# A change to a kernel

A Trainium2 kernel in Tile. Each change is traced through the code before it is run; then its result is given, and at the end why.

## The inputs

From the reference program:

~~~python
D_MODEL = 1024
BATCH = 1
SEQ = 2048
DEPTH = 1
HEAD_DIM = 64
MIX_WIDTH = D_MODEL
ATTN_HEADS = 6
ATTN_KV_HEADS = 2
ATTN_GROUP = ATTN_HEADS // ATTN_KV_HEADS
ATTN_WIDTH = ATTN_HEADS * HEAD_DIM
ATTN_KV_WIDTH = ATTN_KV_HEADS * HEAD_DIM
WINDOW = 128
BLOCK_Q = 128
N_BUCKETS = 32
MAX_EXACT = N_BUCKETS // 2
MAX_DISTANCE = WINDOW
RWKV_HEADS = 6
RWKV_HEAD_DIM = 64
RWKV_WIDTH = RWKV_HEADS * RWKV_HEAD_DIM
D_DECAY_LORA = 32
D_AAA_LORA = 32
D_MV_LORA = 16
D_GATE_LORA = 64
RWKV_SHIFT_COLS = 3 * RWKV_WIDTH + D_DECAY_LORA + D_AAA_LORA + D_GATE_LORA
MEM_TOKENS = 256
MEM_HEADS = 4
MEM_WIDTH = MIX_WIDTH - ATTN_WIDTH - RWKV_WIDTH
IN_BASE = ATTN_WIDTH + 2 * ATTN_KV_WIDTH + RWKV_SHIFT_COLS + MEM_WIDTH
D_FF = 2816
CONV_WIDTH = 3
EPS = 1e-6
GN_EPS = 64e-5
L2_EPS = 1e-12
kernel_name = "hybrid_swa_rwkv7_memory_convffn"
~~~

The reference program's inputs, by name, type and shape:

~~~text
x: float32 [1, 2048, 1024]
mem: float32 [1, 256, 1024]
rel_bias: float32 [32, 6]
mix_norm_g: float32 [1, 1024]
w_in: float32 [1, 1024, 2176]
w_in_vres: float32 [0, 1024, 16]
attn_q_norm: float32 [1, 64]
attn_k_norm: float32 [1, 64]
attn_sinks: float32 [1, 6]
rwkv_mu: float32 [1, 1280]
rwkv_mu_vres: float32 [0, 16]
rwkv_w0: float32 [1, 384]
rwkv_w2: float32 [1, 32, 384]
rwkv_a0: float32 [1, 384]
rwkv_a2: float32 [1, 32, 384]
rwkv_v0: float32 [0, 384]
rwkv_v2: float32 [0, 16, 384]
rwkv_g2: float32 [1, 64, 384]
rwkv_k_k: float32 [1, 384]
rwkv_k_a: float32 [1, 384]
rwkv_r_k: float32 [1, 6, 64]
rwkv_ln_w: float32 [1, 384]
rwkv_ln_b: float32 [1, 384]
mem_norm_g: float32 [1, 1024]
w_mem_kv: float32 [1, 1024, 512]
mem_q_norm: float32 [1, 64]
mem_k_norm: float32 [1, 64]
w_out: float32 [1, 1024, 1024]
ffn_norm_g: float32 [1, 1024]
w_up: float32 [1, 1024, 5632]
conv_w: float32 [1, 3, 5632]
conv_b: float32 [1, 5632]
w_down: float32 [1, 2816, 1024]
~~~

## The kernel

This version passes the check below. Parts that the changes do not touch are left out, as marked.

~~~python
import heapq
import math
import re
from contextlib import ExitStack, contextmanager
import numpy as np
import concourse.bass as bass
from concourse import mybir
F32 = mybir.dt.float32
F32R = mybir.dt.float32r
I32 = mybir.dt.int32
AF = mybir.ActivationFunctionType
ALU = mybir.AluOpType
AX = mybir.AxisListType
PSUM = bass.MemoryType.PSUM
P = 128
SEQ = 2048
D = 1024
KC = D // P
NT = SEQ // P
BLK = 512
NB = SEQ // BLK
TPB = BLK // P
NIN = 17
FF = 2816
NFC = FF // P
HALF = 2 * BLK
STAGES = ((0, 4), (8, 4), (16, 3))
C0 = math.exp(-0.5)
NEG = -1.0e30
CST = {}
# ... lines 31 to 34 left out
CSTW = _off
PPC = {}
# ... lines 37 to 41 left out
PPW = _off
CH_Q, CH_KA, CH_VA, CH_R, CH_K, CH_V, CH_L, CH_M = 0, 3, 4, 5, 8, 11, 14, 15
ORDER = [14, 8, 5, 9, 6, 10, 7, 3, 11, 12, 13, 4, 0, 1, 2, 15, 16]
class View:
    def __init__(self, t, path, shape, box, dt):
        self.t, self.path, self.shape, self.box, self.dt = t, path, tuple(shape), box, dt
    def _to(self, step, shape, box=None, dt=None):
        return View(self.t, self.path + (step,), shape, box or self.box, dt or self.dt)
    def __getitem__(self, idx):
        idx = idx if isinstance(idx, tuple) else (idx,)
        shape, box = [], []
        for d, n in enumerate(self.shape):
            i = idx[d] if d < len(idx) else slice(None)
            if isinstance(i, slice):
                r = range(n)[i]
                shape.append(len(r))
                box.append((r[0], r[-1] + 1))
            else:
                box.append((i, i + 1))
        return self._to(("__getitem__", (idx if len(idx) > 1 else idx[0],), {}), shape, None if self.path else tuple(box))
    def rearrange(self, pat, **kw):
        lhs, rhs = ([g.strip("()").split() for g in re.findall(r"\([^)]*\)|\S+", s)] for s in pat.split("->"))
        size = dict(kw)
        for g, n in zip(lhs, self.shape):
            free = [x for x in g if x not in size]
            for x in free:
                size[x] = n // math.prod(size[y] for y in g if y != x)
        return self._to(("rearrange", (pat,), kw), [math.prod(size[x] for x in g) for g in rhs])
    def bitcast(self, dt):
        return self._to(("bitcast", (dt,), {}), self.shape, dt=dt)
    def unsqueeze(self, i):
        return self._to(("unsqueeze", (i,), {}), self.shape[:i] + (1,) + self.shape[i:])
    def broadcast_to(self, shape):
        return self._to(("broadcast_to", (shape,), {}), shape)
    def ap(self, off, pattern):
        return self._to(("ap", (off, pattern), {}), [n for _, n in pattern])
    def real(self):
        r = self.t.made()
        for f, a, k in self.path:
            r = bass.AP(r.tensor, r.offset + a[0], a[1]) if f == "ap" else getattr(r, f)(*a, **k)
        return r
class Tile_:
    def __init__(self, pool, shape, dt, name, tag, bufs):
        self.pool, self.shape, self.dt, self.name, self.tag, self.bufs = pool, shape, dt, name, tag, bufs
        self.log, self.users, self.obj = [], [], None
    def made(self):
        if self.obj is None:
            kw = {} if self.tag is None else {"tag": self.tag}
            self.obj = self.pool.obj.tile(self.shape, self.dt, name=self.name, bufs=self.bufs, **kw)
        return self.obj
class Pool_:
    def __init__(self, name, bufs, space=None, side=None):
        self.name, self.bufs, self.space, self.side = name, bufs, space, side
        self.rings, self.users, self.obj = {}, [], None
    def tile(self, shape, dt, name, tag=None, bufs=None):
        t = Tile_(self, shape, dt, name, tag, bufs or self.bufs)
        return View(t, (), shape, tuple((0, n) for n in shape), dt)
class Op:
    __slots__ = ("eng", "fn", "a", "k", "dur", "lat", "deps", "succ", "n", "ready", "start", "end", "low", "level", "order", "head", "boost")
class Recorder:
    ENG = ("tensor", "vector", "scalar", "gpsimd", "sync")
    LAT = {"tensor": dict(tensor=0, vector=197, scalar=197, gpsimd=224, sync=200),
# ... lines 104 to 106 left out
    def __init__(self):
        self.ops, self.pools, self.stacks, self.barrier = [], [], {}, {}
        self.boost = 0
        for e in self.ENG:
            setattr(self, e, Engine_(self, e))
    def pool(self, name, bufs, space=None, side=None):
        p = Pool_(name, bufs, space, side)
        self.pools.append(p)
        p.op = self.barrier[space] = self._mark("open", p, [self.barrier[space]] if space in self.barrier else [])
        self.stacks.setdefault((space, side), []).append(p)
        return p
    def close(self, p):
        assert self.stacks[p.space, p.side].pop() is p
        self.barrier[p.space] = self._mark("close", p, [self.barrier[p.space]] + p.users)
    def _mark(self, fn, p, deps):
        o = self._op(None, fn, (p,), {}, 0, 0)
        o.deps, o.order = set(deps), True
        return o
    def _op(self, eng, fn, a, k, dur, lat):
        o = Op()
        o.eng, o.fn, o.a, o.k, o.dur, o.lat, o.order = eng, fn, a, k, dur, lat, False
        o.boost = self.boost
        o.deps, o.n, o.succ, o.head = set(), len(self.ops), [], None
        self.ops.append(o)
        return o
    def add(self, eng, fn, a, k):
        outs = [v for v in (k.get("out"), k.get("accum_out")) if v is not None] or [a[0]]
        ins = [v for v in list(a) + list(k.values()) if isinstance(v, View) and not any(v is w for w in outs)]
        outs = [v for v in outs if isinstance(v, View)]
        dur, lat = cost(eng, fn, a, k)
        o = self._op(eng, fn, a, k, dur, lat)
        for v, w in [(v, False) for v in ins] + [(v, True) for v in outs]:
            t = v.t
            o.deps.add(t.pool.op)
            if not t.users:
                t.pool.rings.setdefault(t.tag or t.name, []).append(t)
            box = v.box if t.pool.space != PSUM else tuple((0, n) for n in t.shape)
            keep = []
            for p, b, pw in t.log:
                if (w or pw) and p is not o and all(x0 < y1 and y0 < x1 for (x0, x1), (y0, y1) in zip(b, box)):
                    o.deps.add(p)
                    if w and all(y0 <= x0 and x1 <= y1 for (x0, x1), (y0, y1) in zip(b, box)):
                        continue
                keep.append((p, b, pw))
            keep.append((o, box, w))
            t.log = keep
            if not t.users or t.users[-1] is not o:
                t.users.append(o)
                t.pool.users.append(o)
        return o
    @contextmanager
    def group(self, whole=False):
        n = len(self.ops)
        yield
        for o in self.ops[n + 1:]:
            o.head = self.ops[n]
            if whole:
                o.head.deps.update(d for d in o.deps if d.n < n)
    def slots(self):
        for p in self.pools:
            for tag, ring in p.rings.items():
                held = []
                for t in ring:
                    if len(held) == t.bufs:
                        q = min(held, key=lambda q: q.users[-1].n)
                        assert q.users[-1].n < t.users[0].n, (p.name, tag, t.name)
                        held.remove(q)
# ... lines 174 to 178 left out
    def delay(self, o, s):
        if o.order or s.order:
            return 0
        return o.lat + 2000 + SLACK if o.lat else self.LAT[o.eng][s.eng]
    def order(self):
        self.slots()
        for o in self.ops:
            for d in o.deps:
                d.succ.append(o)
        best, out = None, self.ops
        for k in range(PASSES):
            follower = {}
            for o in reversed(out):
                o.level = o.dur + max((s.level + self.delay(o, s) for s in o.succ), default=0)
                o.level += o.boost
                if k and o.eng in CHAINED:
                    if o.eng in follower:
                        o.level = max(o.level, o.dur + follower[o.eng].level)
                    follower[o.eng] = o
            for o in self.ops:
                if o.head:
                    o.level = o.head.level
            out = self.run()
            end = max(o.end for o in out)
            if best is None or end < best[0]:
                best = end, out, [(o.start, o.end, o.ready) for o in out]
        for o, (o.start, o.end, o.ready) in zip(*best[1:]):
            pass
        return best[1]
    def run(self):
# ... lines 209 to 215 left out
        def release(o):
            o.ready = 0.0
            for d in o.deps:
# ... lines 219 to 222 left out
                else:
                    t = d.end + (900 + SLACK if d.lat else self.LAT[d.eng][o.eng])
                o.ready = max(o.ready, t)
            if o.eng is None:
                o.start = o.end = o.ready
                out.append(o)
                follow(o)
            else:
                heapq.heappush(soon[o.eng], (o.ready, o.n, o))
        def follow(o):
            for s in o.succ:
                left[s] -= 1
                if left[s] == 0:
                    release(s)
        for o in ops:
            if not o.deps:
                release(o)
        while True:
            best = None
            for e in self.ENG:
# ... lines 243 to 246 left out
                else:
                    continue
                if best is None or t < best[0]:
                    best = (t, e)
            if best is None:
                break
            t, e = best
            while soon[e] and soon[e][0][0] <= t:
                o = heapq.heappop(soon[e])[2]
                heapq.heappush(now[e], (-o.level, o.n, o))
            o = heapq.heappop(now[e])[2]
            if soon[e] and o.dur > 150:
                c = min((c for c in soon[e] if c[0] < t + min(WAIT, o.dur) and c[2].level > o.level), default=None)
                if c:
                    heapq.heappush(now[e], (-o.level, o.n, o))
# ... lines 262 to 264 left out
            if o.lat:
                free[e] = t + (max(o.dur, DMAQ * o.lat) if e == "sync" else o.dur)
                hw = max(hw, t) + 475
                dma = max(dma, hw + 650) + o.lat
                o.end = dma + (500 if e == "gpsimd" else 0)
            else:
                o.end = free[e] = t + o.dur
            out.append(o)
            follow(o)
        assert len(out) == len(ops)
        return out
    def emit(self, tc):
        nc, open_ = tc.nc, {}
        real = lambda v: v.real() if isinstance(v, View) else v
        out = self.out = self.order()
        with tc.manual_schedule():
            for o in out:
                if o.eng is None:
                    p = o.a[0]
                    if o.fn == "open":
                        kw = {k: v for k, v in (("space", p.space), ("side", p.side)) if v is not None}
                        open_[p] = tc.tile_pool(name=p.name, bufs=p.bufs, reuse_waits="tile", **kw)
                        p.obj = open_[p].__enter__()
                    else:
                        open_.pop(p).__exit__(None, None, None)
                else:
                    getattr(getattr(nc, o.eng), o.fn)(*map(real, o.a), **{k: real(v) for k, v in o.k.items()})
        return open_
class Engine_:
    def __init__(self, rec, name):
        self.rec, self.name = rec, name
    def __getattr__(self, fn):
        return lambda *a, **k: self.rec.add(self.name, fn, a, k)
WAIT = 100
SLACK = 1500
WR = 4
WS = 3
WA = 3
WBB = 3
TB = 3
UB = 3
PASSES = 1
BOOST = 0
COL64 = 65
DMAQ = 1
WB = (2, 3)
OPB = 2
CHAINED = ("tensor",)
def cost(eng, fn, a, k):
    out = k["out"] if "out" in k else a[0]
    n = math.prod(out.shape[1:])
    vecs = sum(isinstance(k.get(v), View) for v in ("scalar", "scalar1", "scalar2", "bias", "scale", "accum_out"))
    src = [v for v in (k.get("in_"), k.get("in0"), k.get("in1")) if isinstance(v, View)]
    psum = any(v.t.pool.space == PSUM for v in src + [out] if isinstance(v, View))
    if fn == "dma_start":
        v = out if isinstance(out, View) else k["in_"]
        size = max(4 * math.prod(v.shape), 20000)
        return (1050, size / 360) if eng == "gpsimd" else (60, size / 360)
    if eng == "tensor":
        if fn == "transpose":
            return 109, 0
        m, c = math.prod(a[1].shape[1:]), math.prod(a[2].shape[1:])
        if out.box[0][0] >= 64:
            return COL64, 0
        if a[1].dt == F32R:
            return max(c / 2.4, m / 1.2) + 14, 0
        return 2 * (max(c / 1.2, m / 1.2) + 2), 0
    if fn in ("reduce_max", "reduce_sum"):
        n = math.prod(k["in_"].shape[1:])
    if eng == "gpsimd":
        if k.get("op") == ALU.pow:
            return 300 + 165 * n, 0
        return (150 + 2.1 * n if fn == "tensor_tensor" else 122 + 0.6 * n), 0
    if eng == "scalar":
        return (50 if psum else 93) + 93 * vecs + n / 1.2, 0
    if fn in ("tensor_scalar", "tensor_copy") and not psum:
        n /= 2
    return 62 + 67 * vecs + n / 0.96 + (7 if fn == "tensor_tensor" else 0), 0
class K:
    def __init__(self, ctx, tc, a, out):
        self.ctx, self.tc, self.a, self.out = ctx, tc, a, out
        self.nc = self.rec = Recorder()
    def consts(self):
        nc, tc, a = self.nc, self.tc, self.a
        p = self.rec.pool("const", 1)
        self.cp = p
        c = p.tile([P, CSTW], F32, name="cst")
# ... lines 352 to 354 left out
        pp = p.tile([P, PPW], F32, name="pp")
        nc.sync.dma_start(out=pp, in_=a["pp"])
        self.pp = {n: pp[:, o:o + w] for n, (o, w) in PPC.items()}
        self.ident = self.c["ident"]
        self.mh = self.cp.tile([P, 10], F32, name="mh")
        nc.vector.memset(self.mh, -0.5)
        self.one = self.cp.tile([P, 1], F32, name="one")
        nc.vector.memset(self.one, 1.0)
    def bcast(self, tile, vec, n):
        self.nc.sync.dma_start(out=tile, in_=bass.AP(vec.tensor, 0, [[0, P], [1, n]]))
    def setup(self, p, r):
        nc, a = self.nc, self.a
        v = nc.vector
        self.lnw = p.tile([P, 384], F32, name="lnw")
        self.bcast(self.lnw, a["rwkv_ln_w"], 384)
        self.lnb = p.tile([P, 384], F32, name="lnb")
        self.bcast(self.lnb, a["rwkv_ln_b"], 384)
        self.sink = p.tile([P, 6], F32, name="sink")
        self.bcast(self.sink, a["attn_sinks"], 6)
        self.w2 = p.tile([98, 384], F32R, name="w2")
        self.a2 = p.tile([96, 384], F32R, name="a2")
        self.g2 = [p.tile([P, 384], F32R, name=f"g2{n}") for n in "hl"]
        sel = self.c["sel"]
        for dst, src, n in ((self.w2, a["w2p"], 98), (self.a2, a["a2p"], 96)):
            raw, hi, lo = [r.tile([P, 384], F32R if k else F32, name="uv", bufs=4)[0:n] for k in range(3)]
# ... lines 380 to 384 left out
        raw = r.tile([P, 384], F32, name="uv", bufs=4)
# ... lines 386 to 388 left out
        self.nkk = p.tile([P, 3], F32, name="nkk")
        v.tensor_scalar(out=self.nkk, in0=pp["k_k"], scalar1=-1.0, scalar2=None, op0=ALU.mult)
        self.hka = p.tile([P, 3], F32, name="hka")
        v.tensor_scalar(out=self.hka, in0=pp["k_a"], scalar1=0.5, scalar2=None, op0=ALU.mult)
        self.oka = p.tile([P, 3], F32, name="oka")
        v.tensor_scalar(out=self.oka, in0=pp["k_a"], scalar1=-0.5, scalar2=1.0, op0=ALU.mult, op1=ALU.add)
        self.ha0 = p.tile([P, 3], F32, name="ha0")
        v.tensor_scalar(out=self.ha0, in0=pp["a0"], scalar1=0.5, scalar2=None, op0=ALU.mult)
        self.ga = p.tile([P, 1], F32, name="ga")
        v.scalar_tensor_tensor(out=self.ga, in0=pp["gq"], scalar=0.125, in1=pp["gk"], op0=ALU.mult, op1=ALU.mult)
        self.gm = p.tile([P, 1], F32, name="gm")
        v.scalar_tensor_tensor(out=self.gm, in0=pp["gmq"], scalar=0.125, in1=pp["gmk"], op0=ALU.mult, op1=ALU.mult)
        self.om = p.tile([P, 10], F32, name="om")
        v.tensor_scalar(out=self.om, in0=pp["mu"], scalar1=-1.0, scalar2=1.0, op0=ALU.mult, op1=ALU.add)
        self.carry = [p.tile([P, 10], F32, name=f"carry{n}") for n in range(2)]
        nc.vector.memset(self.carry[0], 0.0)
        self.rsb = p.tile([P, NT, 10], F32, name="rsb")
        self.bon = p.tile([P, NT, 6], F32, name="bon")
    def setup_b(self, p):
        nc = self.nc
        self.S = [p.tile([P, 3, P], F32, name=f"S{i}") for i in range(2)]
        self.ND = [p.tile([P, 3, P], F32, name=f"ND{i}") for i in range(1)]
        self.TD = p.tile([P, 3, P], F32, name="TD")
        self.X = [p.tile([64, 12, 64], F32, name=f"X{i}") for i in range(2)]
        for t in self.S + self.ND + [self.TD] + self.X:
            nc.gpsimd.memset(t, 0.0)
    def bias_table(self, ps, p):
        nc, a, ts = self.nc, self.a, p["t"]
        rb = p["x"].tile([33, 6], F32, name="rb", bufs=1)
        nc.vector.memset(rb[32:33], 1.0)
        nc.sync.dma_start(out=rb[0:32], in_=a["rel_bias"])
        oh = p["r"].tile([33, 384], F32, name="oh", tag="bkt", bufs=4)
        nc.sync.dma_start(out=oh, in_=a["oneh"])
        t = ps.tile([P, 512], F32, name="pb", tag="ip")
        nc.tensor.matmul(t[0:6, 0:384], rb, oh, start=True, stop=True)
        s = p["r"].tile([6, 384], F32, name="bs", tag="bkt", bufs=4)
        nc.vector.tensor_copy(out=s, in_=t[0:6, 0:384])
        d = self.dp.tile([6, 384], F32, name="bias_d")
        nc.sync.dma_start(out=d, in_=s)
        ex = p["r"].tile([P, P], F32, name="ex", tag="bkt", bufs=4)
        nc.sync.dma_start(out=ex, in_=a["exch"])
        yield
        for q in range(3):
            tb = p["r"].tile([P, 2, 256], F32, name="tb", tag="ar", bufs=2)
            nc.sync.dma_start(out=tb, in_=d.ap(2 * q * 384, [[1, P], [384, 2], [1, 256]]))
            t = ps.tile([P, 512], F32, name="pb2", tag="ip")
            nc.tensor.matmul(t, ex, tb.rearrange("p h k -> p (h k)"), start=True, stop=True)
            o = p["r"].tile([P, 512], F32, name="tbo", tag="ar", bufs=2)
            nc.vector.tensor_copy(out=o, in_=t)
            self.later(self.dbias[:, q * 512:(q + 1) * 512], o)
    def split_in(self, raw, hi, lo):
        self.nc.scalar.copy(out=hi, in_=raw)
        self.nc.vector.tensor_tensor(out=lo, in0=raw, in1=hi.bitcast(F32), op=ALU.subtract)
        return hi, lo
    def piece(self, wp, src, q, n=(4, 4), raw=None, pre="w"):
        if raw is None:
            raw = wp.tile([P, 512], F32, name=pre + "raw", bufs=n[0])
        self.nc.sync.dma_start(out=raw, in_=src[:, q * 512:(q + 1) * 512])
        return self.split_in(raw, *(wp.tile([P, 512], F32R, name=pre + k, bufs=n[1]) for k in ("hi", "lo")))
    def weights(self, wp, src, n=(4, 4), pre="w"):
        return [self.piece(wp, src, q, n, None, pre) for q in range(2)]
    def later(self, o, i):
        self.nc.sync.dma_start(out=o, in_=i)
    def rms(self, xt, xp, junk):
        nc = self.nc
        ss = xp.tile([P, 1], F32, name="ss", bufs=4)
        nc.scalar.activation(out=junk, in_=xt, func=AF.Square, accum_out=ss)
        nc.vector.tensor_scalar(out=ss, in0=ss, scalar1=1.0 / D, scalar2=1e-6, op0=ALU.mult, op1=ALU.add)
        rs = xp.tile([P, 1], F32, name="rs", bufs=8)
        nc.gpsimd.tensor_tensor(out=rs, in0=ss, in1=self.mh[:, 0:1], op=ALU.pow)
        return rs
    def x_rms(self, p, src):
        xt = p["x"].tile([P, D], F32, name="xt", bufs=2)
        self.nc.sync.dma_start(out=xt, in_=src)
        return self.rms(xt, p["x"], self.tp.tile([P, D], mybir.dt.bfloat16, name="vt", tag="vt", bufs=1))
    def first(self, p, ps, hh, hl):
        nc = self.nc
        g = p["r"].tile([P, 32, 32], F32, name="g0", tag="nb", bufs=1).rearrange("p a b -> p (a b)")
        self.bcast(g, self.a["mix_norm_g"], D)
        for t in range(TPB):
            xt = (p["x"].tile([P, D], F32, name="xt", bufs=2) if t < 2 else
                  p["r"].tile([P, 12, P], F32, name="x0", tag="gmk", bufs=2)
                  .rearrange("p a b -> p (a b)")[:, 0:D])
            nc.sync.dma_start(out=xt, in_=self.a["x"][t * P:(t + 1) * P])
            rs = self.rms(xt, p["x"], self.tp.tile([P, D], mybir.dt.bfloat16, name="vt", tag="vt", bufs=1))
            nc.vector.scalar_tensor_tensor(out=xt, in0=xt, scalar=rs, in1=g, op0=ALU.mult, op1=ALU.mult)
            for q in range(2):
                tp = ps.tile([P, 512], F32, name="tp", tag="ip")
                for k in range(4):
                    kc = 4 * q + k
                    nc.tensor.transpose(tp[:, k * P:(k + 1) * P], xt[:, kc * P:(kc + 1) * P], self.ident)
                k, c = slice(4 * q, 4 * q + 4), slice(t * P, (t + 1) * P)
                self.split_in(tp.rearrange("p (k t) -> p k t", k=4), hh[:, k, c], hl[:, k, c])
    def x_bcast(self, p, ps, rss):
        n = len(rss) * P
        tp = ps.tile([P, 512], F32, name="tps", tag="ip")
        for t, rs in enumerate(rss):
            self.nc.tensor.transpose(tp[:, t * P:(t + 1) * P], rs.broadcast_to([P, P]), self.ident)
        bc = p["x"].tile([P, BLK], F32, name="xb", bufs=1)[:, :n]
        self.nc.scalar.copy(out=bc, in_=tp[:, :n])
        return bc
    def x_scale(self, p, src, bc, g):
        n = bc.shape[1]
        xk = p["x"].tile([P, BLK], F32, name="xk", bufs=3)[:, :n]
        self.nc.sync.dma_start(out=xk, in_=src)
        self.nc.vector.scalar_tensor_tensor(out=xk, in0=xk, scalar=g, in1=bc, op0=ALU.mult, op1=ALU.mult)
        return xk
    def mm3(self, out, lh, ll, rh, rl, first, last):
        nc = self.nc
        nc.tensor.matmul(out, lh, rh, start=first, stop=False)
        nc.tensor.matmul(out, lh, rl, start=False, stop=False)
        nc.tensor.matmul(out, ll, rh, start=False, stop=last)
    def proj(self, ps, w, hh, hl, tag):
        out = ps.tile([P, 512], F32, name="mm", tag=tag)
        with self.rec.group():
            for kc in range(KC):
                s = slice((kc % 4) * P, (kc % 4 + 1) * P)
                wh, wl = w[kc // 4]
                self.mm3(out, wh[:, s], wl[:, s], hh[:, kc], hl[:, kc], kc == 0, kc == KC - 1)
        return out
    def stats(self, ps, sq, out):
        n = out.shape[1]
        tp = ps.tile([P, 512], F32, name="st", tag="ip")[:, 0:n * P]
        for t in range(n):
            self.nc.tensor.transpose(tp[:, t * P:(t + 1) * P], sq[:, t * P:(t + 1) * P], self.ident)
        self.nc.vector.reduce_sum(out=out, in_=tp.rearrange("p (t h d) -> p t h d", t=n, h=2), axis=AX.X)
    def ones_row(self, p):
        nc = self.nc
        ones = p["t"].tile([2, BLK], F32, name="sh", bufs=2)
        nc.vector.memset(ones, 1.0)
        for q in range(NB):
            nc.sync.dma_start(out=self.dlw[96:98, q * BLK:(q + 1) * BLK], in_=ones)
    def memory(self, p, ps):
        nc, a, ts, rp = self.nc, self.a, p["t"], p["r"]
        dv, rec = nc.vector, self.rec
        rec.boost = BOOST
        hs = []
        for q in range(4):
            raw = (p["x"].tile([P, 2, 256], F32, name="xk", bufs=3) if q < 3 else
                   ts.tile([P, 2, 256], F32, name="mk", tag="raw", bufs=2))
            nc.sync.dma_start(out=raw, in_=a["memT"][2 * q * P:2 * (q + 1) * P].rearrange("(k p) t -> p k t", p=P))
            hs.append([ts.tile([P, 2, 256], F32R, name="m", tag=n[q // 2], bufs=2) for n in (("sh", "ks"), ("kp", "tha"))])
# ... lines 531 to 535 left out
            sq = rp.tile([P, 768], F32, name="mq", tag="ar", bufs=2)[:, 0:512] if q else rp.tile([P, 512], F32, name="ma", tag="bk", bufs=1)
# ... lines 537 to 541 left out
        km, vs = rp.tile([P, 2, 256], F32, name="km", tag="rr", bufs=1), []
        def product(c):
            w = [self.piece(p["w"], a["w_mkv"][c], q, WB, ts.tile([P, 512], F32, name="mw", tag="sq", bufs=2) if c == 1 else None)
                 for q in range(2)]
            o = ps.tile([P, 512], F32, name="mm", tag=("mm", "po")[c % 2])[:, 0:256]
            for kc in range(KC):
                q, k = kc // 2, kc % 2
                s = slice((kc % 4) * P, (kc % 4 + 1) * P)
                self.mm3(o, w[kc // 4][0][:, s], w[kc // 4][1][:, s], hs[q][0][:, k], hs[q][1][:, k],
                         kc == 0, kc == KC - 1)
            return o
        os_ = [product(0), product(1)]
        st = ps.tile([P, 512], F32, name="mst", tag="ip")
# ... lines 555 to 557 left out
        r = rp.tile([P, 2], F32, name="mr", tag="mst0", bufs=1)
        dv.tensor_scalar(out=r, in0=st[:, 0:2], scalar1=1.0 / D, scalar2=1e-6, op0=ALU.mult, op1=ALU.add)
        rs = rp.tile([P, 2], F32, name="ms", tag="mst1", bufs=1)
        nc.gpsimd.tensor_tensor(out=rs, in0=r, in1=self.mh[:, 0:2], op=ALU.pow)
        bc = self.x_bcast(p, ps, [rs[:, t:t + 1] for t in range(2)])
        for c in range(4):
            o = os_[c] if c < 2 else product(c)
            if c > 1:
                vs.append(rp.tile([P, 256], F32, name="mr", tag="bkt", bufs=4))
            dv.tensor_tensor(out=km[:, c] if c < 2 else vs[-1], in0=o, in1=bc, op=ALU.mult)
        rec.boost = 0
        yield
        r2s = []
        for c in range(2):
            sq = rp.tile([P, 256], F32, name="msq", tag="ar", bufs=2)
            nc.scalar.activation(out=sq, in_=km[:, c], func=AF.Square)
            s = rp.tile([P, 2, 2], F32, name="mst", tag=f"mst{c}", bufs=1)
            self.stats(ps, sq, s)
            r2s.append(s)
            tp = ps.tile([P, 512], F32, name="tpm", tag="ip")
            for t in range(2):
                nc.tensor.transpose(tp[:, t * P:(t + 1) * P], vs[c][:, t * P:(t + 1) * P], self.ident)
            v = rp.tile([P, 256], F32, name="mv", tag="bkt", bufs=4)
# ... lines 581 to 589 left out
    def load_kv(self, kv):
        nc = self.nc
        self.bias = kv.tile([P, 6, 256], F32, name="bias")
        nc.sync.dma_start(out=self.bias.rearrange("p h k -> p (h k)"), in_=self.dbias)
        km = kv.tile([P, 2, 2, 2, 256], F32R, name="km")
        for r in range(2):
            nc.sync.dma_start(out=km[64 * r:64 * r + 64].bitcast(F32).rearrange("p a b c k -> p (a b c) k"),
                                in_=self.dkm.rearrange("a b (c d) k -> d (a b c) k", d=64))
        self.km = km
        self.vm = kv.tile([P, 2, 256], F32, name="vm")
        nc.sync.dma_start(out=self.vm, in_=self.dvm)
    def rstd2(self, p, sums, n, mean, sfx=""):
        nc = self.nc
        s = p["t"].tile([P, TPB, 2], F32, name="s2" + sfx, bufs=2)
        if mean:
            nc.vector.tensor_scalar(out=s[:, :n], in0=sums, scalar1=1.0 / 64, scalar2=1e-6, op0=ALU.mult, op1=ALU.add)
        else:
            nc.vector.tensor_scalar(out=s[:, :n], in0=sums, scalar1=1e-24, scalar2=None, op0=ALU.max)
        r = p["t"].tile([P, TPB, 2], F32, name="r2" + sfx, bufs=2)
        nc.gpsimd.tensor_tensor(out=r[:, :n], in0=s[:, :n], in1=self.mh[:, 0:2 * n].rearrange("p (a b) -> p a b", b=2),
                                op=ALU.pow)
        return r
    def rsqrt(self, pool, x, n):
        dv = self.nc.vector
        i = pool.tile([P, n], I32, name="rq_i", bufs=2)
        y = pool.tile([P, n], F32, name="rq_y", bufs=2)
        t = pool.tile([P, n], F32, name="rq_t", bufs=2)
        h = pool.tile([P, n], F32, name="rq_h", bufs=2)
# ... lines 618 to 620 left out
        for _ in range(3):
# ... lines 622 to 625 left out
    def spread(self, p, ps, r2, n):
        nc = self.nc
        w = p["t"].tile([P, TPB, P], F32, name="wide", tag="vt", bufs=1)
        nc.vector.tensor_copy(out=w[:, :n].rearrange("p t (h d) -> p t h d", h=2),
                              in_=r2[:, :n].unsqueeze(3).broadcast_to([P, n, 2, 64]))
        bc = ps.tile([P, 512], F32, name="bc", tag="ip")
        for t in range(n):
            nc.tensor.transpose(bc[:, t * P:(t + 1) * P], w[:, t], self.ident)
        return bc
    def ip(self, p, ps, side, x_done):
# ... lines 636 to 638 left out
        hh = p["h"].tile([P, KC, BLK], F32R, name="hh")
        hl = p["h"].tile([P, KC, BLK], F32R, name="hl")
        def x_trans(b):
            for kc in range(KC):
                xk = self.x_scale(p, a["xT"][kc * P:(kc + 1) * P, b * BLK:(b + 1) * BLK], bcs[b], self.pp["gx"][:, kc:kc + 1])
                self.split_in(xk, hh[:, kc], hl[:, kc])
        bcs, rss = {}, []
        def ahead(g, q):
            if g + 1 < len(seq):
                w.setdefault(g + 1, []).append(self.piece(p["w"], a["w_ip"][seq[g + 1][1]], q, WB))
# ... lines 649 to 679 left out
    def halves(self, pool, x, n=BLK):
        return self.split_in(x, *(pool.tile([P, BLK], F32R, name=s, bufs=1)[:, :n] for s in ("qhi", "qlo")))
    def post(self, b, c, o, p, ps):
        nc, a, dv, ts = self.nc, self.a, self.nc.vector, p["t"]
        t0 = b * TPB
        def store(dst, i, src):
            self.later(dst[t0:t0 + TPB, :, i, :].rearrange("t p c -> p t c"),
                       src.rearrange("p (t c) -> p t c", t=TPB))
        def stat(sq):
            s = ts.tile([P, TPB, 2], F32, name="sx", bufs=3)
            self.stats(ps, sq, s)
            return s
        if CH_R <= c <= CH_L:
# ... lines 693 to 697 left out
            r1 = ts.tile([P, BLK], F32, name="raw", bufs=2)
            nc.scalar.activation(out=r1, in_=o, func=AF.Copy, scale=om)
            nc.scalar.copy(out=new, in_=o[:, BLK - 1:BLK])
            s = ts.tile([P, BLK], F32, name=name, bufs=2)
            dv.scalar_tensor_tensor(out=s[:, 1:], in0=o[:, 0:BLK - 1], scalar=mu, in1=r1[:, 1:], op0=ALU.mult, op1=ALU.add)
            dv.scalar_tensor_tensor(out=s[:, 0:1], in0=old, scalar=mu, in1=r1[:, 0:1], op0=ALU.mult, op1=ALU.add)
        if c == CH_L:
# ... lines 705 to 713 left out
            self.lo = ts.tile([96, BLK], F32R, name="lo3", bufs=1)
# ... lines 715 to 718 left out
        if CH_K <= c < CH_V:
            pa = ps.tile([P, 512], F32, name="pa", tag="ip")
            nc.tensor.matmul(pa, self.a2[:, j * P:(j + 1) * P], self.lo, start=True, stop=True)
            th = ts.tile([P, BLK], F32, name="tha", bufs=2)
            nc.scalar.activation(out=th, in_=pa, func=AF.Tanh, scale=0.5, bias=self.ha0[:, j:j + 1])
            kf = ts.tile([P, BLK], F32, name="kp", bufs=2)
# ... lines 725 to 728 left out
            sq = ts.tile([P, BLK], F32, name="sq", bufs=2)
# ... lines 730 to 738 left out
        elif CH_R <= c < CH_K:
            store(self.drk, j, s)
            rk = ts.tile([P, BLK], F32, name="sq", bufs=2)
# ... lines 742 to 745 left out
        elif c == CH_KA:
            ka = ts.tile([P, BLK], F32, name="sh", bufs=2)
            dv.tensor_copy(out=ka, in_=o)
            sq = ts.tile([P, BLK], F32, name="sq", bufs=2)
# ... lines 750 to 759 left out
        elif CH_V <= c < CH_L or c == CH_VA:
            if c == CH_VA:
                j = 3
                s = ts.tile([P, BLK], F32, name="sh", bufs=2)
                nc.scalar.copy(out=s, in_=o)
            yield
            tp = ps.tile([P, 512], F32, name="tpv", tag="ip")
            for t in range(TPB):
                nc.tensor.transpose(tp[:, t * P:(t + 1) * P], s[:, t * P:(t + 1) * P], self.ident)
            vt = ts.tile([P, BLK], F32, name="vt", tag="vt", bufs=1)
            if j < 3:
                heads = lambda x: x.rearrange("p (t h d) -> p t h d", t=TPB, h=2)
                mean = ts.tile([P, TPB, 2], F32, name="vm", bufs=2)
# ... lines 773 to 776 left out
                bv = ts.tile([P, BLK], F32, name="sh", bufs=2)
# ... lines 778 to 789 left out
        else:
            i = c if c < 3 else c - CH_M + 3
            sq = ts.tile([P, BLK], F32, name="sq", bufs=2)
# ... lines 793 to 804 left out
    def load_a(self, i, p):
        nc, at = self.nc, p["a"]
        q = at.tile([P, 2, 5, P], F32R, name="dq", bufs=1)
        k = at.tile([P, 2, 4, P], F32R, name="ka", bufs=1)
# ... lines 809 to 814 left out
        va = at.tile([P, P], F32, name="va", bufs=2)
        nc.sync.dma_start(out=va, in_=self.dv[i * P:(i + 1) * P, 384:512])
        return q, k, va
    def load_w2(self, i, p, st):
        if i % 2 == 0:
            lw = p["r"].tile([98, 2 * P], F32R, name="lw", bufs=2)
            self.nc.sync.dma_start(out=lw.bitcast(F32), in_=self.dlw[:, i * P:(i + 2) * P])
            for k in range(2):
                st["lw", i + k] = lw[:, k * P:(k + 1) * P]
    def load_r(self, i, p, st):
        nc, rp = self.nc, p["r"]
        rr = rp.tile([P, 12, P], F32, name="rr", bufs=1)
        nc.sync.dma_start(out=rr, in_=self.drk[i])
        st["rr", i] = rr
    def load_c(self, i, p, st):
        nc, rp = self.nc, p["r"]
        uvs = []
        for c in range(2):
            uv = rp.tile([P, 384], F32, name="uv", bufs=4)
            nc.sync.dma_start(out=uv[64:128], in_=self.dv[i * P + 64 * c:i * P + 64 * c + 64, 0:384])
            uvs.append(uv)
        st["uv", i] = uvs
    def load_n(self, i, p, st):
        nc, rp = self.nc, p["r"]
        lgd = rp.tile([P, P], F32R, name="lgd", bufs=1)
        nc.sync.dma_start(out=lgd.bitcast(F32), in_=self.dlg[:, i * P:(i + 1) * P])
        bv = rp.tile([P, 384], F32, name="bv", bufs=1)
        nc.sync.dma_start(out=bv, in_=self.dbv[i * P:(i + 1) * P])
        st["lr", i] = lgd, bv
    def attention(self, p, ps):
        nc, dv, at = self.nc, self.nc.vector, p["a"]
        small = lambda name, n: at.tile([P, n], F32, name=name, bufs=2)
        va = None
        for i in range(NT):
# ... lines 849 to 853 left out
            def logits(out, c, hh, ks, lo):
                for w in range(2):
                    nc.tensor.matmul(out[:, lo:], q[:, hh, c], ks(w), start=w == 0, stop=w == 1,
                                     skip_group_check=True)
            def window(hh):
                lg = at.tile([P, 3, 256], F32, name="lg", bufs=3)
                for js in ((0, 1), (2,)):
                    pl = ps.tile([P, 512], F32, name="pl", tag="ip")
# ... lines 862 to 883 left out
            def values(hh, lg, po):
                for w in ws:
                    tp = ps.tile([P, 512], F32, name="tpa", tag="ip")
                    for j in range(3):
                        nc.tensor.transpose(tp[:, j * P:(j + 1) * P], lg[:, j, w * P:(w + 1) * P], self.ident)
                    pt = at.tile([P, 512], F32, name="pt", bufs=2)
                    nc.scalar.copy(out=pt[:, :384], in_=tp[:, :384])
                    nc.tensor.matmul(po[64 * hh:64 * hh + 64, :384], vts[w][:, 64 * hh:64 * hh + 64], pt[:, :384],
                                     start=w == ws[0], stop=w == 1, skip_group_check=True)
            def memory(j):
                pl = ps.tile([P, 512], F32, name="plm", tag="ip")
# ... lines 895 to 900 left out
                e = at.tile([P, 3, 256], F32, name="em", tag="lg", bufs=3)
# ... lines 902 to 908 left out
            def mem_values(j, e, pm):
                tp = ps.tile([P, 512], F32, name="tpm2", tag="ip")
# ... lines 911 to 914 left out
                pt = at.tile([P, 512], F32, name="ptm", tag="pt", bufs=2)
# ... lines 916 to 922 left out
            def finish(o, n, first):
                cat = at.tile([P, 3, P], F32, name="cat", bufs=1)
                nc.scalar.copy(out=cat[:, :n], in_=o[:, :n * P].rearrange("p (j t) -> p j t", j=n))
                self.later(self.dcat[i][:, first:first + n], cat[:, :n])
# ... lines 927 to 932 left out
            po = ps.tile([P, 512], F32, name="po", tag="po")
# ... lines 934 to 938 left out
            pm = ps.tile([P, 512], F32, name="pm", tag="po")
# ... lines 940 to 943 left out
    def rwkv_front(self, i, p, ps, st):
# ... lines 945 to 948 left out
        pz = ps.tile([P, 512], F32, name="pz", tag="f")
        nc.tensor.matmul(pz[:, :384], lw, self.w2, start=True, stop=True)
        sg = rp.tile([P, 384], F32, name="sg", tag="ysq", bufs=1)
        nc.scalar.activation(out=sg, in_=pz[:, :384], func=AF.Tanh, scale=0.5)
        dv.tensor_scalar(out=sg, in0=sg, scalar1=0.5, scalar2=0.5, op0=ALU.mult, op1=ALU.add)
        pc = ps.tile([P, 512], F32, name="pc", tag="f")
        for j in range(3):
            nc.tensor.matmul(pc[:, j * 130:(j + 1) * 130], sg[:, j * P:(j + 1) * P], self.c["tri"], start=True, stop=True)
        ep = rp.tile([P, 3, 2, 65], F32, name="ep", bufs=1)
        em = rp.tile([P, 3, 2, 65], F32, name="em_", bufs=1)
# ... lines 959 to 961 left out
        gam = rp.tile([P, 2, 3], F32, name="gam", bufs=5)
        f["gam"] = gam
        el = rp.tile([P, 3], F32, name="el", bufs=3)
# ... lines 965 to 971 left out
    def rwkv_front_g(self, i, f, p, ps, st):
# ... lines 973 to 976 left out
        f["ar"] = ar = rp.tile([P, 3, 2, 2, 64], F32, name="ar", bufs=2)
        bk = rp.tile([P, 3, 2, 2, 64], F32, name="bk", bufs=1)
# ... lines 979 to 985 left out
        f["gm"] = gm = rp.tile([P, 12, P], F32, name="gmk", bufs=2)
        mk = self.c["mask"].unsqueeze(1).broadcast_to([P, 3, P])
        for c in range(2):
            gv = gm[:, 6 * c:6 * c + 6].rearrange("p (j h) t -> p h j t", h=2)
            pgs = [ps.tile([P, 512], F32, name="pg", tag="f") for _ in range(2)]
# ... lines 991 to 999 left out
        for c in range(2):
            bkt = rp.tile([P, 384], F32, name="bkt", bufs=4)
            f["bkt"].append(bkt)
            tp = ps.tile([P, 512], F32, name="tpb", tag="f")
# ... lines 1004 to 1006 left out
        nbd = self.dp.tile([24, 1024], F32, name=f"nbd{i}")
# ... lines 1008 to 1010 left out
        nb = rp.tile([96, 32, 32], F32, name="nb", bufs=1)
# ... lines 1012 to 1016 left out
        x = rp.tile([96, 8, 32], F32, name="xinv", bufs=2)
        nc.scalar.copy(out=x, in_=self.c["x0"][0:96].rearrange("p (j t) -> p j t", j=8))
        tmp = rp.tile([96, 8, 32], F32, name="xtmp", bufs=1)
# ... lines 1020 to 1024 left out
        xbd = self.dp.tile([96, 256], F32, name=f"xbd{i}")
        nc.sync.dma_start(out=xbd, in_=x.rearrange("p j t -> p (j t)"))
        f["xbd"] = xbd
    def rwkv_front_b(self, i, f, p, ps, st):
        nc, dv = self.nc, self.nc.vector
        rp, xbd = p["r"], f["xbd"]
        xa = rp.tile([P, 6, 32], F32, name="xa", bufs=2)
# ... lines 1032 to 1037 left out
        xT = rp.tile([P, 3, 32], F32, name="xT", bufs=2)
        dv.transpose(out=xT.rearrange("p a b -> p (a b)"), in_=xa[:, 0:3].rearrange("p a b -> p (a b)"))
        nd, td = self.ND[0], self.TD
        p1 = ps.tile([P, 512], F32, name="p1", tag="ch")
# ... lines 1042 to 1047 left out
        px = ps.tile([P, 512], F32, name="px", tag="ch")
# ... lines 1049 to 1054 left out
    def rwkv_chain(self, i, f, p, ps, st):
# ... lines 1056 to 1058 left out
        y = rp.tile([P, 384], F32, name="y", bufs=1)
        for c in range(2):
# ... lines 1061 to 1063 left out
            xt, qa = f["xt"][:, 6 * c:6 * c + 6], rp.tile([64, 384], F32, name="qa", bufs=1)
            pq = ps.tile([P, 512], F32, name="pq", tag="ch")
# ... lines 1066 to 1073 left out
            pu = ps.tile([P, 512], F32, name="pu", tag="ch")
# ... lines 1075 to 1081 left out
            if n < 2 * NT - 1:
                pS = ps.tile([P, 512], F32, name="pS", tag="ch")
# ... lines 1084 to 1099 left out
    def rwkv_norm(self, i, f, p, ps, st):
# ... lines 1101 to 1104 left out
        sq = rp.tile([P, 384], F32, name="ysq", bufs=1)
        nc.scalar.activation(out=sq, in_=y, func=AF.Square)
        s2 = rp.tile([P, 6], F32, name="s2", bufs=3)
# ... lines 1108 to 1115 left out
        pg = ps.tile([P, 512], F32, name="pgt", tag="ch")
# ... lines 1117 to 1119 left out
        tp = ps.tile([P, 512], F32, name="tpy", tag="ch")
        for j in range(3):
            nc.tensor.transpose(tp[:, j * P:(j + 1) * P], y[:, j * P:(j + 1) * P], self.ident)
        cat = rp.tile([P, 384], F32, name="catb", tag="ysq", bufs=1)
        nc.scalar.copy(out=cat, in_=tp[:, :384])
        self.later(self.dcat[i][:, 3:6], cat.rearrange("p (j t) -> p j t", j=3))
    def outproj(self, p, ps):
        nc, a, dv, op = self.nc, self.a, self.nc.vector, p["o"]
        ch = op.tile([P, KC, BLK], F32R, name="ch", bufs=1)
        cl = op.tile([P, KC, BLK], F32R, name="cl", bufs=1)
        for b in range(NB):
            col = slice(b * BLK, (b + 1) * BLK)
            for kc in range(KC):
                raw = op.tile([P, TPB, P], F32, name="cr", bufs=3)
                nc.sync.dma_start(out=raw, in_=self.dcat[b * TPB:(b + 1) * TPB, :, kc, :].rearrange("t p c -> p t c"))
                self.split_in(raw.rearrange("p t c -> p (t c)"), ch[:, kc], cl[:, kc])
            ss = op.tile([P, BLK], F32, name="ss", bufs=1)
            for m in range(KC):
                xk = op.tile([P, BLK], F32, name="xk", bufs=3)
# ... lines 1139 to 1142 left out
                sq = op.tile([P, BLK], F32, name="sq", bufs=2) if m else ss
# ... lines 1144 to 1146 left out
            st = ps.tile([P, 512], F32, name="st2", tag="mm")
            for t in range(TPB):
                nc.tensor.matmul(st[:, t:t + 1], ss[:, t * P:(t + 1) * P], self.one, start=True, stop=True)
            s = op.tile([P, TPB], F32, name="s", bufs=2)
            dv.tensor_scalar(out=s, in0=st[:, 0:TPB], scalar1=1.0 / D, scalar2=1e-6, op0=ALU.mult, op1=ALU.add)
            r = op.tile([P, TPB], F32, name="r", bufs=2)
            nc.gpsimd.tensor_tensor(out=r, in0=s, in1=self.mh[:, 0:TPB], op=ALU.pow)
            tp = ps.tile([P, 512], F32, name="tpr", tag="mm")
            nc.tensor.transpose(tp[0:TPB, 0:P], r, self.ident)
            rt = op.tile([TPB, P], F32, name="rt", bufs=2)
            nc.scalar.copy(out=rt, in_=tp[0:TPB, 0:P])
            nc.sync.dma_start(out=self.drs[b], in_=rt)
    def combined(self, lo, hi, tile):
        dv = self.nc.vector
        b11, b12, b21, b22 = lo[:, :BLK], lo[:, BLK:], hi[:, :BLK], hi[:, BLK:]
        t1, t2, t4 = (tile() for _ in range(3))
        dv.tensor_tensor(out=t1, in0=b12, in1=b11, op=ALU.subtract)
        dv.tensor_tensor(out=t2, in0=b22, in1=t1, op=ALU.subtract)
        dv.tensor_tensor(out=b12, in0=b22, in1=b12, op=ALU.subtract)
        dv.tensor_tensor(out=t4, in0=b21, in1=t2, op=ALU.subtract)
        return b11, b21, t2, t1, b12, b22, t4
    def to_dram(self, dst, lo, hi, tile):
        for m, t in enumerate(self.combined(lo, hi, tile)):
            self.nc.sync.dma_start(out=dst[m], in_=t)
    def from_dram(self, slots, nk, src, tile):
        for m, (h, l) in enumerate(slots):
            for k in range(nk):
                t = tile()
                self.nc.sync.dma_start(out=t, in_=src(k)[m])
                self.split_in(t, h[:, k], l[:, k])
# ... lines 1177 to 1189 left out
    def operands(self, w1, w2, src):
        raw = []
        for i in range(2):
            for q in range(2):
                v = src(i, q)
                r = w1.tile([P, 512], F32, name="wraw", bufs=WR)[:, :v.shape[-1]]
# ... lines 1196 to 1199 left out
        def sub(x, y, op=ALU.subtract):
            t = w1.tile([P, 512], F32, name="ws", bufs=WS)[:, :m]
            self.nc.vector.tensor_tensor(out=t, in0=x, in1=y, op=op)
            return t
        def put(x, w, n):
            return self.split_in(x, *(w.tile([P, 512], F32R, name="w" + k, bufs=n)[:, :m] for k in ("hi", "lo")))
# ... lines 1206 to 1214 left out
    def seven(self, ps, w, slots, nk, use):
        x, y, z = (ps.tile([P, BLK], F32, name="u" + t, tag=t) for t in ("f", "ch", "ip"))
        for i, o in enumerate((x, z, x, y, x, y, x)):
            (wh, wl), (h, l) = next(w), slots[i]
            with self.rec.group():
                for k in range(nk):
                    s = slice(k * P, (k + 1) * P)
                    for m, (a, b) in enumerate(((wh, h), (wh, l), (wl, h))):
                        self.nc.tensor.matmul(o, a[:, s], b[:, k], start=i in (0, 1, 3) and k + m == 0,
                                              stop=k == nk - 1 and m == 2, skip_group_check=True)
            use(i, o)
    def ffn_up(self, j, slots, w1, w2, up, ps):
# ... lines 1227 to 1230 left out
        us = [up.tile([P, HALF + 2], F32, name="ub", bufs=UB) for _ in cs]
# ... lines 1232 to 1235 left out
        def use(i, o):
            if i in (0, 2, 3):
                k[i] = up.tile([P, BLK], F32, name="kt", bufs=TB)
                nc.scalar.copy(out=k[i], in_=o)
            if i == 1:
                dv.tensor_tensor(out=us[0][:, lo], in0=o, in1=k[0], op=ALU.add)
            elif i == 4:
                dv.tensor_tensor(out=us[1][:, hi], in0=o, in1=k[3], op=ALU.add)
            elif i == 5:
                dv.tensor_tensor(out=us[0][:, hi], in0=o, in1=k[2], op=ALU.add)
            elif i == 6:
                nc.scalar.copy(out=us[1][:, lo], in_=o)
        self.seven(ps, self.operands(w1, w2, lambda i, q: a["w_up"][cs[i]][:, q * 512:(q + 1) * 512]), slots, 4, use)
        r = []
        for u, c in zip(us, cs):
            dv.tensor_copy(out=self.ucar[:, c], in_=u[:, HALF:])
            uc = up.tile([P, HALF], F32, name="uc", bufs=5)
# ... lines 1253 to 1261 left out
    def ffn_down(self, i, k0, nk, slots, w1, w2, ps, acc):
        lo, hi = slice(0, BLK), slice(BLK, HALF)
        m1, m2 = acc[:, i], acc[:, i + 4]
        to = [(m1[:, lo],), (m1[:, lo],), (m1[:, hi],), (m2[:, hi],), (m2[:, hi],), (m1[:, hi],), (m2[:, lo],)]
        def use(s, o):
            for c in to[s]:
                self.nc.vector.tensor_tensor(out=c, in0=o, in1=c, op=ALU.add)
        self.seven(ps, self.operands(w1, w2, lambda c, q: self.a["w_down"][i + 4 * c][:, (k0 + nk * q) * P:(k0 + nk * (q + 1)) * P]),
                   slots, nk, use)
    def feed_forward(self, ps):
        rec, pool, nc = self.rec, self.rec.pool, self.nc
        up = pool("fu", 1, side="right")
        self.ucar = up.tile([P, 2 * NFC, 2], F32, name="ucar")
# ... lines 1275 to 1277 left out
        short = lambda: up.tile([P, BLK], F32, name="tt", bufs=4)
        wide = lambda name: up.tile([P, HALF], F32, name="uc", bufs=5)
        back = lambda: tr.tile([P, BLK], F32, name="tr")
# ... lines 1281 to 1294 left out
        acc = ap.tile([P, KC, HALF], F32, name="acc")
# ... lines 1296 to 1309 left out
    def run(self):
        tc, rec = self.tc, self.rec
        self.dp = dp = rec.pool("dram", 1, space=bass.MemoryType.DRAM)
        self.dq = dp.tile([NT, 2, 2, 64, 5, P], F32, name="dq_")
        self.dk = dp.tile([NT, 64, 2, 2, P], F32, name="dk_")
        self.dbv = dp.tile([SEQ, 384], F32, name="dbv_")
        self.drk = dp.tile([NT, P, 12, P], F32, name="drk_")
        self.dv = dp.tile([SEQ, 512], F32, name="dv_")
        self.dlw = dp.tile([98, SEQ], F32, name="dlw_")
        self.dlg = dp.tile([P, SEQ], F32, name="dlg_")
        self.dcat = dp.tile([NT, P, KC, P], F32, name="dcat_")
        self.dbias = dp.tile([P, 1536], F32, name="dbias_")
        self.dkm = dp.tile([2, 2, P, 256], F32, name="dkm_")
        self.dvm = dp.tile([P, 2, 256], F32, name="dvm_")
        self.dx2 = dp.tile([KC, P, SEQ], F32, name="dx2_")
        self.drs = [dp.tile([TPB, P], F32, name=f"drs{b}") for b in range(NB)]
        self.dg = [[dp.tile([7, P, BLK], F32, name=f"dg{h}_{k}") for k in range(NFC // 2)] for h in range(2)]
        self.dh = [dp.tile([7, P, BLK], F32, name=f"dh{k}") for k in range(4)]
# ... lines 1328 to 1330 left out
        p1 = p["p1"] = pool("p1", 1)
# ... lines 1332 to 1334 left out
        class Tagged:
            def tile(s_, shape, dt, name, tag):
                return pss[tag].tile(shape, dt, name=name, tag=tag)
# ... lines 1338 to 1371 left out
        def side(g):
            for _ in range(starts.get(g, 0)):
                next(rw, None)
            if atn and (g - 52) * 72 // 16 >= 0:
                for _ in range((g - 51) * 72 // 16 - (g - 52) * 72 // 16):
                    next(atn[0], None)
# ... lines 1378 to 1380 left out
        def x_done():
            rec.close(p["x"])
            p["kv"] = pool("kv", 1)
            self.load_kv(p["kv"])
            p["a"] = pool("a", 2)
            atn.append(self.attention(p, ps))
# ... lines 1387 to 1391 left out
        for _ in rw:
# ... lines 1393 to 1400 left out
        self.slots = [[hp.tile([P, 4, BLK], F32R, name=f"h2{k}{i}") for k in "hl"] for i in range(7)]
        wide = lambda name: rp.tile([P, HALF], F32, name=name, bufs=1 if name == "bc" else 2)
        for k, r in self.normalised(0, wide):
            for (h, l), t in zip(self.slots, self.combined(*r, lambda: rp.tile([P, BLK], F32, name="tt", bufs=3))):
# ... lines 1405 to 1411 left out
def consts_np():
    f = np.float32
    c = np.zeros((P, CSTW), f)
    def put(n, m):
        o, w = CST[n]
        c[:m.shape[0], o:o + m.shape[1]] = m
# ... lines 1418 to 1426 left out
    put("mask", np.tile(np.concatenate([s < t, s <= t], 1).astype(f), (2, 1)))
# ... lines 1428 to 1436 left out
def onehot_np():
    o = np.zeros((33, 384), np.float32)
    for m in range(384):
        dist = 255 - m
        if 0 <= dist < 128:
            bk = dist if dist < 16 else min(31, 16 + int(math.log(dist / 16.0) / math.log(8.0) * 16))
            o[bk, m] = 1
        else:
            o[32, m] = NEG
    return o
def layout(i):
# ... lines 1448 to 1469 left out
    def put(n, m):
        o, wd = PPC[n]
        pp[:, o:o + wd] = m.reshape(P, wd)
# ... lines 1473 to 1477 left out
    for n, k in (("gq", "attn_q_norm"), ("gk", "attn_k_norm"), ("gmq", "mem_q_norm"), ("gmk", "mem_k_norm")):
        put(n, np.tile(g[k][0], 2)[:, None])
# ... lines 1480 to 1488 left out
def build(tc, a, out, **kw):
    with ExitStack() as ctx:
        K(ctx, tc, a, out).run(**kw)
def kernel(**inputs):
# ... lines 1493 to 1497 left out
    a = {k: nc.dram_tensor(k + "_in", v.shape, mybir.dt.from_np(v.dtype), kind="ExternalInput").ap()
         for k, v in arrays.items()}
    out = nc.dram_tensor("out0", (D, SEQ), F32, kind="ExternalOutput").ap()
# ... lines 1501 to 1505 left out
~~~

## The check

Each version is built for the chip and then run in the instruction-level simulator with its race detector on. The run must end, and the outputs must be finite and agree with the reference within bounds. A version can fail by a data race, a semaphore race, a deadlock, NaN or inf, wrong values, a read of memory that it has not written, or a refusal by the build. The simulator fills memory that was never written with NaN and refuses most reads of bytes that still belong to an earlier tile. Tile gives a tile its slot at its first write; tiles of one tag take their slots in the order in which the code first writes them, while other ready work may be reordered; a deadlock over slots is found when the kernel is built.

## Change 1, to the kernel above

~~~diff
--- before.py
+++ after.py
@@ -273,10 +273,19 @@
             follow(o)
         assert len(out) == len(ops)
         return out
+    def spin(self, nc, o, gap):
+        v = o.a[0]
+        (p0, p1), (c0, c1) = v.box
+        n = min(c1 - c0, P)
+        t = v.t.made()[p0:p1, c0:c0 + n]
+        a, b = self.warm.real()[:, 0:p1 - p0], self.warm.real()[:, 0:n]
+        for _ in range(int(min(gap, 2500) * 0.8 / (n / 0.6 + 4))):
+            nc.tensor.matmul(t, a, b, start=True, stop=True, skip_group_check=True)
     def emit(self, tc):
         nc, open_ = tc.nc, {}
         real = lambda v: v.real() if isinstance(v, View) else v
         out = self.out = self.order()
+        last, seen = 0.0, False
         with tc.manual_schedule():
             for o in out:
                 if o.eng is None:
@@ -288,6 +297,11 @@
                     else:
                         open_.pop(p).__exit__(None, None, None)
                 else:
+                    if o.eng == "tensor":
+                        if seen and (o.fn == "transpose" or o.k["start"]):
+                            self.spin(nc, o, o.start - last)
+                        seen = seen or o.fn == "transpose"
+                        last = o.end
                     getattr(getattr(nc, o.eng), o.fn)(*map(real, o.a), **{k: real(v) for k, v in o.k.items()})
         return open_
 class Engine_:
@@ -355,7 +369,7 @@
         pp = p.tile([P, PPW], F32, name="pp")
         nc.sync.dma_start(out=pp, in_=a["pp"])
         self.pp = {n: pp[:, o:o + w] for n, (o, w) in PPC.items()}
-        self.ident = self.c["ident"]
+        self.ident = self.rec.warm = self.c["ident"]
         self.mh = self.cp.tile([P, 10], F32, name="mh")
         nc.vector.memset(self.mh, -0.5)
         self.one = self.cp.tile([P, 1], F32, name="one")
~~~

### Trace

1. The diff, hunk by hunk.
 - New `Recorder.spin(nc, o, gap)`: emits extra `nc.tensor.matmul` calls into part of the PSUM tile of `o.a[0]`, both operands slices of `self.warm`, `start=True, stop=True`.
 - `emit`: adds `last, seen = 0.0, False`.
 - `emit`: before a tensor op that is a transpose or has `start` true, calls `spin` with `o.start - last`; then updates `seen` and `last`.
 - `consts`: `self.rec.warm` becomes a second name for `self.c["ident"]`. No pool, tag or tile is added.

2. Does `self.warm` exist, and does it hold data? `self.nc = self.rec = Recorder()` makes `rec` the object whose `emit` runs, and it has no `__slots__`. `consts` sets the name while recording, before emission. `spin` is skipped until `seen`, which only a transpose sets. The printed transposes all take `self.ident`, so the ident bytes already have a writer by then. The cst load itself (lines 352 to 354) is left out. The dummy read is an ordinary instruction under Tile, so it also waits for that load.

3. How many dummies are issued? For n = 128 one dummy is counted as 128/0.6 + 4 = 217.3 ns. A gap of 100 gives int(80/217.3) = 0, a gap of 272 gives 1, and a gap of 2500 or more gives int(2000/217.3) = 9. For `st[:, t:t+1]` n = 1, the divisor is 5.67 and the maximum is 352. A negative gap gives an empty range. The counts are finite and change no dependency.

4. Operand legality. `t` is `[p0:p1, c0:c0+n]`, `a` is `[128, p1-p0]`, `b` is `[128, n]`, with n at most 128, so shapes agree: K=128, M=p1-p0, N=n. Examples:
 - proj `mm`: box (0,128),(0,512) gives out [128,128].
 - `po[64*hh:64*hh+64, :384]` with hh=1: out [64:128, 0:128], `a` [128,64].
 - `tp[0:TPB, 0:P]`: out [4,128], `a` [128,4].
 - `pc[:, 130:260]`: out columns 130 to 257, inside one 2 KiB bank.

 Both operands are F32 in SBUF and the output is F32 in PSUM. The output's start partition is the real op's own, taken from the same box. Every printed PSUM tile is 2-D, so unpacking two box entries works.

5. Can a dummy damage a result already in the tile? If its area lies inside the area that `o` overwrites, nothing is lost. In `first`, `tp[:, k*P:(k+1)*P]` is the first indexing, the path is empty, and the box is exact: k=0 gives 0:128, k=2 gives 256:384, k=3 gives 384:512. The same holds for `tps`, `bc`, `tpa`, `tpv` and `tpy`.

6. The box is not exact after a second step. `__getitem__` passes `None if self.path`, and `_to` then keeps `self.box`. In `stats`, `tp = ps.tile(...)[:, 0:n * P]` has box (0,512) for n=4, and each `tp[:, t * P:(t + 1) * P]` keeps it. A dummy before t=1, 2 or 3 would write columns 0:128, which hold transpose 0. This would give wrong sums if a gap of at least 272 could occur there.

7. Can it? The four transposes read one `sq` tile, and `sq` has no further writer between them. Because PSUM boxes are widened to the whole tile in `add`, t=1 depends on t=0, with `LAT` tensor to tensor = 0. After t=0 is placed, `follow(o)` releases t=1 with ready = max(readiness of sq, t0.end) = t0.end, exactly when the engine becomes free. From then on the engine has ready work. It either takes t=1 or another op, and each placed op resets `last`. The only visible deliberate idling is the look-ahead, limited to `c[0] < t + min(WAIT, o.dur)` with `WAIT = 100` and only for `o.dur > 150`. Deferring pushes the op back, but any one hop stays under 100, far below 272. A transpose lasts 109, so it is not deferred itself. Thus t=1, 2, 3 see a count of 0, while t=0 may see up to 9, on columns it rewrites. Lines 262 to 264 and 243 to 246 are left out. The margin rests on the printed rule.

8. `logits` writes `out[:, lo:]`. Its callers (in 862 to 883 and 895 to 900) are left out. If `out` is an already sliced piece of `pl`, the box is that piece. A dummy on w=0 then touches that piece only, before its values are made. If `lo` is not 0, the columns below it get identity values instead of nothing. No printed line reads them.

9. `has_written` bits. The Trainium skill's PSUM page says that `first_mm` clears the bits of the whole bank over the quadrants written. Could a dummy cut an open accumulation? It is issued only where `o` has `start` or is a transpose. A `start` matmul clears the same bank over the same quadrants anyway when the box partitions are the real ones. For `po`, head 0 uses partitions 0:64 and head 1 uses 64:128; each dummy stays in its own half, so head 0's group survives. In `seven`, x starts at i=0, z at i=1 and y at i=3, each in another tag's bank. Before i=2, 4, 5, 6 `start` is False and there is no spin, so the partial sums in x, y and z stay. After a dummy on z in columns 0:128, the real `start=True` on 512 columns clears and overwrites. `mm3` starts only at kc=0, likewise.

10. Slot and order questions. The dummy may be the tile's first write, through `v.t.made()`, the same call that `real` makes a moment later for `o`. First writes of a tag keep their order. The dummy waits for the slot and for readers of the bank, as `o` must; it waits for no input of `o`. No cycle arises. PE against ScalarE or VectorE on the bank is ordered by Tile, since dummies are emitted as normal instructions. PE writes among themselves land in issue order, per the skill's tensor page, which has matmuls start and complete in program order. Row tiles are the exception there: a dummy uses all 128 rows, so it overlaps any row tile instead of running beside it.

11. Can the ident bytes be gone late in the kernel? Dummies are absent from `p.users`, so a close of `const` would not wait for them by that list. `const` sits at the bottom of its stack, `close` asserts LIFO, and each mark depends on `self.barrier[p.space]`, hence on the later SBUF pools' closes and their users. No printed line closes `self.cp`; lines 1393 to 1400 are left out.

12. `o.k["start"]`: every printed matmul passes `start` by keyword. Those in left-out rwkv lines cannot be checked. Their output slices also matter for step 6; `cost` reads `out.box[0][0] >= 64`, which works with direct slices of the tile.

13. Weighing. No certain fault was found. The riskiest access is the dummy in `stats`, aimed at columns 0:128 whichever block is next; the zero-latency chain with `WAIT = 100` keeps its count at 0 there. What remains is a left-out rwkv view with an inexact box and a late input, which would give wrong values. The forecast is a pass.

Verdict before the run: it passes the check (chance of passing: 77 in 100).

### Result

The version passed the check. It also gave the right result on a Trainium2 chip.

## Why change 1 passed

A near version read memory that it had not written, or went out of bounds:

~~~text
RuntimeError: Attempt to read data for sbuf tensor cst_162 (id: 37) accessed memory that's uninitialized
~~~

From that version to this one:

~~~diff
--- before.py
+++ after.py
@@ -286,5 +286,5 @@
         real = lambda v: v.real() if isinstance(v, View) else v
         out = self.out = self.order()
-        last = 0.0
+        last, seen = 0.0, False
         with tc.manual_schedule():
             for o in out:
@@ -299,6 +299,7 @@
                 else:
                     if o.eng == "tensor":
-                        if self.warm and (o.fn == "transpose" or o.k["start"]):
+                        if seen and (o.fn == "transpose" or o.k["start"]):
                             self.spin(nc, o, o.start - last)
+                        seen = seen or o.fn == "transpose"
                         last = o.end
                     getattr(getattr(nc, o.eng), o.fn)(*map(real, o.a), **{k: real(v) for k, v in o.k.items()})
~~~

The easiest place to break was the first dummy matmul's read of `self.warm`, which is the `ident` part of `cst`. `spin` runs during `emit`, after the Recorder has ordered its ops, so a dummy creates no recorded dependency on the load of `cst`. Emission could place one ahead of that load.

The near version tested `self.warm`. A `View` defines no truth value, so the test is always true after `consts`. With `last = 0.0`, the first tensor op with `start` true shows its whole start time as a gap. Likely one such as the matmul of `rb` and `oh` in `bias_table`, or a `memory` product, came before the load; neither reads `cst`. The message names `cst_162` as uninitialized. It does not name the reader.

This version sets `seen = seen or o.fn == "transpose"` after the test, so even the first transpose gets no dummy. Each printed `tensor.transpose` takes `self.ident`, and `add` records its dependency on the writer of those bytes, so every later dummy is emitted after that writer. Tile then supplies the wait.

The deciding rule, that a read must be emitted after the write it needs, comes from the code's emission order and the message. The chip run also gave the right result.

The trace in hindsight. The forecast was right. Step 2 decided it: `spin` is skipped until a transpose, which itself needs ident, has been seen. The counts recompute: 0 for a gap of 100, 1 for 272, 9 for 2500 at n = 128, and 352 at n = 1. Step 7 closes the inexact box in `stats` from the zero tensor latency and `WAIT = 100`, but lines in `run` are left out. Steps 8, 11 and 12 also rest partly on left-out lines, and step 10's remark on row tiles is a guess. The runs settle that no doubt about unseen views caused a visible error in this build; they do not show each gap count.

To carry over. When instructions are injected at emission, outside the recorder's dependency graph, check that each operand's writer has already been emitted before the first injected read. A guard works if it waits for a recorded op that reads the same bytes.
